# A change to a kernel

A Trainium2 kernel in raw Bass. Each change is traced through the code before it is run; then its result is given, and at the end why.

## The inputs

From the reference program:

~~~python
D_MODEL = 1024
BATCH = 1
SEQ = 256
DEPTH = 2
HEAD_DIM = 64
HEADS_PER_GROUP = 8
DILATION_GROUPS = ((128, 1), (512, 4), (2048, 16))
N_GROUPS = len(DILATION_GROUPS)
N_ATTN_HEADS = N_GROUPS * HEADS_PER_GROUP
QKV_WIDTH = N_ATTN_HEADS * HEAD_DIM
ATTN_OUT = HEADS_PER_GROUP * HEAD_DIM
CONV_WIDTH = D_MODEL
CONV_K = 3
D_FF = ((8 * D_MODEL // 3) + 127) // 128 * 128
IN_WIDTH = 3 * QKV_WIDTH + 3 * CONV_WIDTH + 2 * D_MODEL
NUM_BUCKETS = 32
MAX_DISTANCE = 2048
BLOCK = 128
N_SUB = 3
EPS = 1e-6
NEG_INF = -1e30
MLSTM_INNER = 2 * D_MODEL
MLSTM_HEADS = 4
MLSTM_HEAD_DIM = MLSTM_INNER // MLSTM_HEADS
MLSTM_CONV = 4
QKV_BLOCK = 4
MLSTM_CHUNK = 128
S5_GROUP = 16
S5_GROUPS = D_MODEL // S5_GROUP
S5_STATE = 64
S5_CHUNK = 128
DT_MIN = 0.001
DT_MAX = 0.1
D_FF_2 = 2816
N_EXPERTS = 8
TOP_K = 2
N_EVEN = (DEPTH + 1) // 2
N_ODD = DEPTH // 2
DEEPNORM_ALPHA = (2 * DEPTH) ** 0.25
DEEPNORM_BETA = (8 * DEPTH) ** -0.25
LN_EPS = 1e-5
_drawn_inputs = setup_inputs
def setup_inputs(seed=0):
    out = dict(first_inputs(seed))
    for name, value in second_inputs(seed + 1).items():
        if name != "x":
            out[name + "_2"] = value
    return out
def setup_inputs(seed=0):
    import zlib
    import numpy as np
    out = dict(_drawn_inputs(seed))
    spreads = {}
    factors = {'ada_b_2': 3.736,
     'ln_mix_g_2': 3.49,
     'ln_mix_b_2': 3.45,
     'ln_ffn_g_2': 3.708,
     'ln_ffn_b_2': 3.578,
     'mlstm_conv_b_2': 8.0,
     'mlstm_norm_w_2': 8.0,
     'mlstm_skip_2': 8.0,
     's5_lambda_re_2': 64.0,
     's5_lambda_im_2': 64.0,
     's5_b_re_2': 64.0,
     's5_b_im_2': 62.944,
     's5_c_re_2': 41.848,
     's5_c_im_2': 59.536,
     's5_log_dt_2': 60.096,
     's5_b_glu_2': 8.0}
    for name, (base, spread) in spreads.items():
        noise = np.random.default_rng([zlib.crc32(name.encode()), seed]).standard_normal(out[name].shape)
        drawn = base * np.exp(spread * noise) if base else spread * noise
        out[name] = __import__('jax').numpy.asarray(drawn.astype(out[name].dtype))
    for name, factor in factors.items():
        out[name] = (out[name] * factor).astype(out[name].dtype)
    return out
~~~

## The kernel

This version passes the check below. Parts that the changes do not touch are left out, as marked.

~~~python
from contextlib import ExitStack
import numpy as np
import concourse.bass as bass
from concourse import mybir
F32 = mybir.dt.float32
U32 = mybir.dt.uint32
I32 = mybir.dt.int32
ALU = mybir.AluOpType
ACT = mybir.ActivationFunctionType
AX = mybir.AxisListType.X
P = 128
D = 1024
S = 256
DEPTH = 2
DT = D // P
TT = S // P
FT = 22
HD = 64
HG = 8
NG = 3
# ... lines 21 to 25 left out
MT = 16
MH = 4
# ... lines 28 to 41 left out
SLOTS = 3
WIDE = 2 * FT * P
BANKS = 8
LIN = 4
NARROW = 96
class Linear:
    def __init__(self, chunks, groups, width, source, adas=0, **also):
        self.chunks, self.groups, self.width, self.source = chunks, groups, width, source
        self.adas, self.also = adas, also
        self.full, self.free = [0] * LIN, [0] * LIN
        self.at = []
        for j in range(chunks):
            row = []
            for m in range(groups):
                b = (j * groups + m) % LIN
                row.append((b, self.full[b], self.free[b]))
                self.free[b] += 1
                if m < groups - 1:
                    self.full[b] += 1
            self.at.append(row)
            if j == SLOTS - 1:
                self.per_full, self.per_free = list(self.full), list(self.free)
        self.order = [(kind, n) for n in range(max(chunks, adas))
                      for kind, many in (("ada", adas), ("main", chunks)) if n < many]
        both = bool(chunks and adas)
        self.rounds = (min(chunks, adas) if both else max(chunks, adas)) // SLOTS
        self.step = 2 if both else 1
    def counts(self):
        c = {"chunk": self.chunks + self.adas, "of " + self.source: self.chunks, **self.also}
        for b in range(LIN):
            c[f"full{b}"] = self.full[b]
            c[f"free{b}"] = self.free[b]
# ... lines 74 to 79 stand in the diff
        c[f"full{name[1:]}"] = n
        c[f"free{name[1:]}"] = n
    return c
def with_(counts, **more):
    return {**counts, **more}
def stages():
    up = lambda src, adas=0: Linear(11, 4, 32 * P, src, adas)
    down = lambda src: Linear(4, 2, 44 * P, src)
# ... lines 88 to 111 left out
    second = {
# ... lines 113 to 124 left out
        "up3": up("up_3", 12), "down3": down("down_3"),
        "s5_b": with_(uses(b0=1, b1=1, b2=1, b3=1), s5_dt=1, s5_turns=1, s5_trig=1, s5_bar=1),
        "ln1": ln,
        "s5": with_(uses(b0=DT, b1=DT, b2=DT, b3=DT, b4=DT), turns=DT, waves=DT,
                    sums=DT, back=DT, reals=DT, states=DT),
        "s5_gelu": {"y": 1, "gelu": 1},
        "glu": Linear(4, 4, 32 * P, "glu"), "ln2": ln,
        "router": with_(uses(b4=2, b5=1), top=1, ratio=1, gate=1, picked=1),
# ... lines 133 to 141 stand in the diff
class Plan:
    def __init__(self):
        self.stage, self.base, self.period = {}, {}, {}
        total = {}
        for part, times in stages():
            start, run = dict(total), dict(total)
# ... lines 148 to 154 stand in the diff
                assert period["chunk"] % SLOTS == 0
            for name in part:
                self.period[name] = period
            total = {k: start.get(k, 0) + n * times for k, n in period.items()}
        self.total = total
class Place:
    def __init__(self, plan, name, rep=0):
        self.name, self.what, self.rep = name, plan.stage[name], rep
        self.base, self.period = plan.base[name], plan.period[name]
    def of(self, signal, k=0, i=0, per=0):
        n = self.base.get(signal, 0) + k
        for reg, step in ((self.rep, self.period.get(signal, 0)), (i, per)):
            if isinstance(reg, int):
                n = n + reg * step
            elif step:
                n = reg * step + n
        return n
    def slot(self, pos, i=0, step=1):
        n = self.base.get("chunk", 0) + pos
        use = n // SLOTS
        for reg, per in ((self.rep, self.period["chunk"] // SLOTS), (i, step)):
            if isinstance(reg, int):
                use = use + reg * per
            elif per:
                use = reg * per + use
        return n % SLOTS, use
def walk(p, loop, main=None, ada=None):
    lin, do = p.what, {"main": main, "ada": ada}
    first = SLOTS * lin.step * lin.rounds
# ... lines 184 to 188 left out
    else:
        first = 0
# ... lines 191 to 193 left out
def loop_on(eng):
    def loop(times):
        with eng.Fori(0, times) as i:
            yield i
    return loop
def at(i, step, k):
    return i * step + k if not isinstance(i, int) else i * step + k
class Steps:
    def __init__(self, eng, periods):
        self.eng, self.periods = eng, periods
        self.n, self.rounds = 0, []
# ... lines 205 to 207 left out
    def count(self, but=0):
# ... lines 209 to 212 left out
    def loop(self, name, times):
        with self.eng.Fori(0, times) as i:
            start = self.n
            self.rounds.append((i, self.periods.get(name, 1)))
            yield i
            self.rounds.pop()
            self.periods[name] = self.n - start
        self.n = start + self.periods[name] * times
# ... lines 221 to 234 left out
def build(nc, dram, out, periods):
    plan = Plan()
    with ExitStack() as ctx:
        sb = lambda name, shape, dt=F32: ctx.enter_context(nc.sbuf_tensor(name, shape, dt))
        sem = lambda name: ctx.enter_context(nc.semaphore(name))
        psum = ctx.enter_context(nc.psum_tensor("psum", [P, BANKS * 512], F32))
        bank = lambda b: psum[:, b * 512:(b + 1) * 512]
        half = lambda b, k=0: psum[:, b * 512 + k * S:b * 512 + (k + 1) * S]
        ring = sb("ring", [P, SLOTS, WIDE])
        x = sb("x_t", [P, DT, S])
        h = sb("h_t", [P, DT, S])
        work = sb("work", [P, 112 * S])
        vec = sb("vec", [P, VECS])
        ident = sb("ident", [P, P])
# ... lines 249 to 270 left out
        mid, act2 = tiles(0, FT), tiles(FT, 2)
# ... lines 272 to 287 left out
        row = lambda k: work[0:MH, (12 + k) * S:(13 + k) * S] if k < 4 else work[0:MH, (76 + k) * S:(77 + k) * S]
# ... lines 289 to 308 left out
        sel, sel_gate = tiles(24, TT), tiles(26, TT)
        gate_sel = tiles(28, TT)
        acc = tiles(36, DT)
        chosen = small[:, 152:152 + TT * NE]
        chosen_t, ranks_t = work[0:NE, 30 * S:31 * S], work[0:NE, 31 * S:32 * S]
        h_tok = flat(44, 8).rearrange("p (t n) -> p t n", t=TT)
# ... lines 315 to 322 left out
        signal = {k: sem(k.replace(" ", "_")) for k in sorted(plan.total)
                  if k != "chunk" and not k.startswith("of ")}
        bank_free = [signal[f"free{b}"] for b in range(BANKS)]
        bank_full = [signal[f"full{b}"] for b in range(BANKS)]
        chunk_in = [sem(f"chunk_in{s}") for s in range(SLOTS)]
        chunk_done = [sem(f"chunk_done{s}") for s in range(SLOTS)]
# ... lines 329 to 340 left out
        dve_done = sem("dve_done")
        pool_done = sem("pool_done")
        block = ctx.enter_context(nc.Block())
        def place(name, rep=0):
            return Place(plan, name, rep)
        def reads(p, b, k=0, i=0, per=0):
            return p.of(f"free{b}", k + 1, i, per)
        def products(p, b, k=0, i=0, per=0):
            return p.of(f"full{b}", k + 1, i, per)
        def last_ada(p):
            return p.slot(p.what.order.index(("ada", p.what.adas - 1)))
        def group_end(p, j, m, i, where):
            if m == p.what.groups - 1:
# ... lines 354 to 359 stand in the diff
                             (one_hot, dram["one_hot"]), (off_mask, dram["off_mask"]),
                             (table, dram["rel_bias"]),
                             (bgate[:, :], dram["b_gates"]),
                             (iota8[:, :], dram["iota8"])):
                sp.dma_start(dst, src).then_inc(small_in, 16)
            def stream(p):
                def load(source, width):
                    def chunk(n, i, where):
                        slot, use = where
                        src = dram[source][p.of("of " + source, n, i, SLOTS)]
                        sp.wait_ge(chunk_done[slot], use + 1)
# ... lines 371 to 381 stand in the diff
                else:
                    for n in names:
                        stream(place(n))
            sp.wait_ge(y_set_act, 2)
            sp.wait_ge(y_set_dve, 2)
            sp.dma_start(out.rearrange("b (t p) d -> p (b t) d", p=P), y_tok).then_inc(stored, 16)
            sp.wait_ge(stored, 16)
        @block.tensor
        def _(pe):
            loop = loop_on(pe)
            def chunk_landed(where):
                slot, use = where
                pe.wait_ge(chunk_in[slot], use * 16 + 16)
                return slot
            def close(ins, p, j, m, slot):
                b = p.what.at[j][m][0]
                if m == p.what.groups - 1:
# ... lines 399 to 407 stand in the diff
                    slot = chunk_landed(where)
                    for m in range(lin.groups):
                        b, _, k_free = lin.at[j][m]
                        pe.wait_ge(bank_free[b], reads(p, b, k_free, i, 0 if isinstance(i, int) else lin.per_free[b]))
                        for k in range(depth):
# ... lines 413 to 421 stand in the diff
                for k in range(DT):
                    mm = pe.matmul(half(b), ones[:, :], src[:, k, :], start=(k == 0), stop=(k == DT - 1))
                mm.then_inc(signal[f"full{b}"], 1)
            def norm(p):
                pe.wait_ge(bank_free[5], reads(p, 5))
                for k in range(DT):
                    pe.wait_ge(signal["squares"], p.of("squares", k + 1))
                    mm = pe.matmul(half(5), ones[:, :], h[:, k, :], start=(k == 0), stop=(k == DT - 1))
                mm.then_inc(signal["full5"], 1)
# ... lines 431 to 442 left out
            def ffn(up, down, ready=None):
                linear(up, lambda k, n: h[:, k, :], ready)
                for b in range(LIN):
                    pe.wait_ge(bank_free[b], reads(down, b))
                linear(down, lambda k, n: mid[:, k, :])
            def v_product(p):
                for j in range(3):
                    slot = chunk_landed(p.slot(j))
                    for m in range(4):
                        b, _, k_free = p.what.at[j][m]
                        t, n = m // 2, m % 2
                        pe.wait_ge(bank_free[b], reads(p, b, k_free))
# ... lines 455 to 459 left out
            def logits(p, g):
                for n in range(HG):
# ... lines 462 to 466 left out
                    pe.matmul(o[:, P:P + S], q[:, P:S], k, start=True, stop=True)\
                        .then_inc(signal[f"full{b}"], 1)
            def mix(p, g, lp):
                for n in range(HG):
# ... lines 471 to 476 left out
                    mm.then_inc(signal[f"full{b}"], 1)
# ... lines 478 to 555 left out
            slot = chunk_landed(p.slot(0))
# ... lines 557 to 568 left out
            for t in range(TT):
                for k in range(3 * MT):
                    src = (mq, mk, mvt)[k // MT][:, k % MT, t * P:(t + 1) * P]
# ... lines 572 to 608 left out
            parts = lambda t: ((0, 0),) if t == 0 else ((P, 0), (S, 1))
# ... lines 610 to 642 left out
            for r, src in enumerate((bar_re, bar_im)):
                for f in range(DT):
# ... lines 645 to 648 left out
                    if f % 4 == 3:
                        mm.then_inc(signal[f"full{b}"], 1)
            layer_norm(place("ln1"))
            p = place("s5")
            def states_in(f):
                pe.wait_ge(signal["h"], place("ln1").of("h", f + 1))
                for j in range(4):
# ... lines 656 to 659 left out
                    mm.then_inc(signal[f"full{j}"], 1)
# ... lines 661 to 690 left out
            for t in range(TT):
                for f in range(DT):
# ... lines 693 to 696 left out
                    if f % 4 == 3:
                        mm.then_inc(signal[f"full{b}"], 1)
# ... lines 699 to 701 left out
            for t in range(TT):
                pe.transpose(psum[0:NE, 5 * 512 + t * P:5 * 512 + (t + 1) * P],
                             chosen[:, t * NE:(t + 1) * NE], ident[:, :])
            for t in range(TT):
                mm = pe.matmul(psum[0:1, 5 * 512 + S:5 * 512 + S + NE], ones[:, 0:1],
                               chosen[:, t * NE:(t + 1) * NE], start=(t == 0), stop=(t == TT - 1))
            mm.then_inc(signal["full5"], 1)
            pe.wait_ge(bank_free[5], reads(p, 5, 0) + 1)
            pe.wait_ge(bank_free[4], reads(p, 4, 1))
            for t in range(TT):
# ... lines 712 to 765 stand in the diff
                    expert(e, NARROW)
                with pe.Else():
                    expert(e, S)
            layer_norm(place("ln3"))
            p = place("store")
            pe.wait_ge(signal["h"], place("ln3").of("h", DT))
            for t in range(TT):
                for f in range(DT):
# ... lines 774 to 777 left out
                    if f % 4 == 3:
                        mm.then_inc(signal[f"full{b}"], 1)
        @block.scalar
        def _(act):
            steps = Steps(act, periods["act"])
            def evacuate(p, mine, do):
                lin = p.what
                def chunk(j, i, where):
                    for m in mine:
                        b, _, k = lin.at[j][m]
                        act.wait_ge(*group_end(p, j, m, i, where))
                        do(j, m, i, half(b)).then_inc(bank_free[b], 1)
                walk(p, loop_on(act), chunk)
            def gated(p, func, buf, bias_col=None):
                lin = p.what
                def chunk(j, i, where):
                    for m in (0, 2):
                        b, _, k = lin.at[j][m]
                        act.wait_ge(*group_end(p, j, m, i, where))
                        act.wait_ge(bank_free[b + 1], reads(p, b + 1, k, i, 0 if isinstance(i, int) else lin.per_free[b]))
                        act.activation(buf[:, m // 2, :], half(b), func).then_inc(bank_free[b], 1)
                walk(p, loop_on(act), chunk)
# ... lines 800 to 823 left out
            def mix(p, g):
                for b in range(LIN):
                    act.wait_ge(bank_free[b], reads(p, b))
                for n in range(1, HG, 2):
                    act.wait_ge(bank_full[5], products(p, 5, n // 2))
                    act.activation(prob_t[:, n, :], bank(5)[:, 0:3 * P], ACT.Copy).then_inc(bank_free[5], 1)
                act.wait_ge(bank_full[7], products(p, 7))
                act.activation(o_g[:, g, 1, :], bank(7), ACT.Copy).then_inc(bank_free[7], 1)
# ... lines 832 to 881 left out
            for t in range(TT):
                for b in (0, 2):
                    act.wait_ge(*group_end(p, 0, t * LIN + b, 0, p.slot(0)))
                    act.activation(mv[:, t, b * 512:(b + 1) * 512], bank(b), ACT.Copy).then_inc(bank_free[b], 1)
            p = place("gates")
            act.wait_ge(bank_free[5], reads(p, 5, 0) + 1)
            act.activation(row(2), row(1), ACT.Abs).then_inc(act_done, steps.one())
            act.wait_ge(act_done, steps.count())
            act.activation(row(2), row(2), ACT.Exp, scale=-1.0).then_inc(act_done, steps.one())
            act.wait_ge(act_done, steps.count())
            act.activation(row(2), row(2), ACT.Ln, bias=1.0).then_inc(signal["gate_logs"], 1)
# ... lines 893 to 912 left out
            for f in range(DT):
# ... lines 914 to 922 left out
                if f > 1:
                    act.wait_ge(bank_full[4], products(p, 4, f - 2))
                    act.activation(y_t[:, f - 2, :], half(4), ACT.Copy).then_inc(bank_free[4], 1)
                act.wait_ge(signal["waves"], p.of("waves", f + 1))
            for f in (DT - 2, DT - 1):
                act.wait_ge(bank_full[4], products(p, 4, f))
                act.activation(y_t[:, f, :], half(4), ACT.Copy).then_inc(bank_free[4], 1)
# ... lines 930 to 933 left out
            for j in range(4):
                for m in (0, 2):
                    b, _, k = p.what.at[j][m]
                    act.wait_ge(*group_end(p, j, m + 1, 0, p.slot(j)))
# ... lines 938 to 942 left out
            p = place("router")
            act.wait_ge(signal["top"], p.of("top", 1))
            act.activation(small[:, 128:130], small[:, 128:130], ACT.Exp).then_inc(signal["ratio"], 1)
            p = place("tokens")
            for b in (1, 3):
                act.wait_ge(bank_full[b], products(p, b))
# ... lines 949 to 961 stand in the diff
            p = place("store")
            for b in (1, 3):
                act.wait_ge(bank_full[b], products(p, b))
                act.activation(y_tok[:, b // 2, (b % 2) * 512:(b % 2 + 1) * 512], bank(b), ACT.Copy)\
                    .then_inc(y_set_act, 1)
        @block.vector
        def _(dve):
            steps = Steps(dve, periods["dve"])
            def loop(p):
                return lambda times: steps.loop(f"{p.name} chunks", times)
            def ada_sums(p):
                def chunk(n, i, where):
                    slot, use = where
                    dve.wait_ge(chunk_in[slot], use * 16 + 16)
# ... lines 976 to 982 left out
                    e.then_inc(chunk_done[slot], 1)
                return chunk
            def ada_next(p, col, bias_cols):
                n = 4 * p.what.adas
                slot, use = last_ada(p)
                dve.wait_ge(chunk_done[slot], use + 2)
# ... lines 989 to 991 left out
            def evacuate(p, mine, do, sums=None):
                lin = p.what
                def chunk(j, i, where):
                    for m in mine:
                        dve.wait_ge(*group_end(p, j, m, i, where))
                        do(j, m, i, half(lin.at[j][m][0])).then_inc(bank_free[lin.at[j][m][0]], 1)
                walk(p, loop(p), chunk, sums)
            def gated(p, buf, dst, sums=None):
                lin = p.what
                def chunk(j, i, where):
                    for m in (1, 3):
                        b, _, k = lin.at[j][m]
                        dve.wait_ge(*group_end(p, j, m, i, where))
                        dve.wait_ge(bank_free[b - 1], reads(p, b - 1, lin.at[j][m - 1][2], i, 0 if isinstance(i, int) else lin.per_free[b - 1]) + 1)
                        o = dst[:, at(i, 6, 2 * j + m // 2), :]
                        dve.tensor_tensor(o, buf[:, m // 2, :], half(b), ALU.mult).then_inc(bank_free[b], 1)
                walk(p, loop(p), chunk, sums)
            def add_to_x(p, scale):
                lin = p.what
                for j in range(lin.chunks):
                    for m in range(lin.groups):
                        f, b = j * lin.groups + m, lin.at[j][m][0]
                        dve.wait_ge(*group_end(p, j, m, 0, p.slot(j)))
# ... lines 1015 to 1019 left out
            def mean_square(p, b, eps):
                dve.wait_ge(bank_full[b], products(p, b))
                dve.tensor_scalar(rms[:, :], half(b), 1.0 / D, eps, ALU.mult, ALU.add).then_inc(bank_free[b], 1)
# ... lines 1023 to 1332 left out
            for n in range(MH):
                for t in range(TT):
                    c, part = t * MH + n, hn[:, t, n * 512:(n + 1) * 512]
# ... lines 1336 to 1473 left out
            for j in range(4):
                for m in (0, 2):
                    b, _, k = p.what.at[j][m]
# ... lines 1477 to 1530 left out
            dve.wait_ge(bank_full[5], products(p, 5))
# ... lines 1532 to 1539 left out
            for b in (0, 2):
                dve.wait_ge(bank_full[b], products(p, b))
                dve.tensor_copy(h_tok[:, b // 2, (b % 2) * 512:(b % 2 + 1) * 512], bank(b)).then_inc(bank_free[b], 1)
            dve.memset(listed[:, NE, :], 0.0).then_inc(dve_done, steps.one())
            p = place("router")
            dve.wait_ge(bank_full[4], products(p, 4, 1))
# ... lines 1546 to 1549 left out
            def pick(e):
                dve.wait_ge(dve_done, steps.count())
                dve.tensor_copy(now[:, :], listed[:, e, :]).then_inc(dve_done, steps.one())
                dve.wait_ge(dve_done, steps.count())
                for t in range(TT):
                    dve.tensor_scalar(sel[:, t, :], time, now[:, t:t + 1], None, ALU.is_equal).then_inc(dve_done, steps.one())
                for t in range(TT):
                    e_last = dve.tensor_scalar(sel_gate[:, t, :], time, now[:, t:t + 1],
                                               now[:, TT + t:TT + t + 1], ALU.is_equal, ALU.mult)
                    if t < TT - 1:
                        e_last.then_inc(dve_done, steps.one())
                dve.wait_ge(dve_done, steps.count())
                e_last.then_inc(signal["picked"], 1)
            pick(0)
            dve.memset(acc[:, :, :], 0.0).then_inc(dve_done, steps.one())
# ... lines 1565 to 1585 stand in the diff
                dve.scalar_tensor_tensor(x[:, f, :], acc[:, f, :], mod1[:, 5 * DT + f:5 * DT + f + 1],
                                         x[:, f, :], ALU.mult, ALU.add).then_inc(dve_done, steps.one())
            dve.wait_ge(dve_done, steps.count())
            dve.sem_inc(x_summed, 1)
            layer_norm(place("ln3"), vcol("ln_ffn_g_2", DT, DT), vcol("ln_ffn_b_2", DT, DT))
            p = place("store")
            for b in (0, 2):
                dve.wait_ge(bank_full[b], products(p, b))
                dve.tensor_copy(y_tok[:, b // 2, (b % 2) * 512:(b % 2 + 1) * 512], bank(b))\
                    .then_inc(y_set_dve, 1)
        @block.gpsimd
        def _(pool):
            steps = Steps(pool, periods["pool"])
            for b in range(BANKS):
                pool.sem_inc(signal[f"free{b}"], 1)
            for s in range(SLOTS):
                pool.sem_inc(chunk_done[s], 1)
            def load_cond(row):
                src = bass.AP(dram["cond"].tensor, row * D, [[0, P], [1, D]])
                pool.dma_start(cond[:, :], src).then_inc(signal["cond_in"], 16)
# ... lines 1606 to 1608 left out
            pool.dma_start(dram["bias_rows"], bias_row[:, 0:383]).then_inc(rows_out, 16)
            pool.wait_ge(rows_out, 16)
            src = bass.AP(dram["bias_rows"].tensor, P - 1, [[383, NG * HG], [-1, P], [1, S]])
            pool.dma_start(dram["bias_table"], src).then_inc(table_out, 16)
            pool.wait_ge(table_out, 16)
            for l in range(DEPTH):
                for g in range(NG):
# ... lines 1616 to 1623 left out
                    src = dram["bias_table"][g * HG:(g + 1) * HG].rearrange("h i j -> i h j")
                    pool.dma_start(bias[:, :, :], src).then_inc(signal["bias_in"], 16)
                slot, use = last_ada(place("qk", l))
                pool.wait_ge(chunk_done[slot], use + 2)
# ... lines 1628 to 1630 left out
            pool.dma_start(w_gate_m, dram["m_gates"]).then_inc(mgate_in, 16)
            pool.dma_start(tri, dram["tri"]).then_inc(mgate_in, 16)
            for b in range(LIN):
                pool.wait_ge(bank_free[b], reads(place("ln0"), b))
            for dst, name in ((b_re, "s5_b_re"), (b_im, "s5_b_im"), (c_re, "s5_c_re"), (c_im, "s5_c_im"),
                              (time, "time")):
                pool.dma_start(dst, dram[name]).then_inc(s5_in, 16)
# ... lines 1638 to 1650 left out
            def reals(f):
                pool.wait_ge(signal["back"], p.of("back", f + 1))
                if f:
                    pool.wait_ge(bank_full[4], products(p, 4, f - 1))
# ... lines 1655 to 1669 left out
            pool.dma_start(w_router, dram["router"]).then_inc(route_in, 16)
def by_tile(w, per_chunk):
    k, n = w.shape
    t = w.reshape(k // P, P, n // P, P).transpose(2, 1, 0, 3).reshape(n // P, P, k)
    return t.reshape(-1, per_chunk, P, k).transpose(0, 2, 1, 3).reshape(-1, P, per_chunk * k)
def paired(a, b):
    k, n = a.shape
    both = np.stack([a.reshape(k, n // P, P), b.reshape(k, n // P, P)], axis=2)
    return by_tile(both.reshape(k, 2 * n), 4)
def by_output(w):
    k, n = w.shape
    return w.T.reshape(n // 512, 4, P, k).transpose(0, 2, 1, 3).reshape(n // 512, P, 4 * k)
# ... lines 1682 to 1689 stand in the diff
    w = w.reshape(n, 32, 4, 4)
    for b in range(32):
        t[:, b, :, b, :] = w[:, b]
    return t.reshape(n, P, P).transpose(1, 0, 2).reshape(1, P, n * P)
def states(w):
    t = np.zeros((ST, 2, 64, 2, 16), w.dtype)
# ... lines 1696 to 1698 left out
def columns(v):
# ... lines 1700 to 1718 left out
def layout(a):
    qkv = 3 * VW
    cat = lambda parts: np.concatenate(parts, axis=0)
    w_in = a["w_in"]
    part = lambda l, n: w_in[l][:, qkv + n * D:qkv + (n + 1) * D]
    two = range(DEPTH)
    arrays = {
# ... lines 1726 to 1732 left out
        "down": cat([by_tile(a["ffn_w_down"][l, n], 2) for l in two for n in range(2)]),
# ... lines 1734 to 1746 left out
        "m_gates": a["mlstm_w_gates_2"][0].reshape(3 * MT, P, 2 * MH).transpose(1, 0, 2),
        "m_out": by_tile(a["mlstm_w_out_2"][0], 2),
        "up_3": paired(a["ffn_w13_2"][0][:, 0:FT * P], a["ffn_w13_2"][0][:, FT * P:]),
        "down_3": by_tile(a["ffn_w2_2"][0], 2),
        "s5_b_re": states(a["s5_b_re_2"][0]), "s5_b_im": states(a["s5_b_im_2"][0]),
        "s5_c_re": states(a["s5_c_re_2"][0].transpose(0, 2, 1)),
# ... lines 1753 to 1760 stand in the diff
def s5_states(name, v):
    return np.repeat(v.reshape(-1), 64) if name == "s5_log_dt_2" else v
def program(nc, arrays, periods):
    dram = {}
    for name, a in arrays.items():
        dram[name] = nc.dram_tensor(f"in_{name}_dram", a.shape, mybir.dt.from_np(a.dtype),
                                    kind="ExternalInput").ap()
    dram["m_v_again"] = dram["m_v"]
    dram["bias_rows"] = nc.dram_tensor("bias_rows_dram", (NG * HG, 383), F32, kind="Internal").ap()
    dram["bias_table"] = nc.dram_tensor("bias_table_dram", (NG * HG, P, S), F32, kind="Internal").ap()
# ... lines 1771 to 1782 left out
~~~

## The check

Each version is built for the chip and then run in the instruction-level simulator with its race detector on. The run must end, and the outputs must be finite and agree with the reference within bounds. A version can fail by a data race, a semaphore race, a deadlock, NaN or inf, wrong values, a read of memory that it has not written, or a refusal by the build. The simulator fills memory that was never written with NaN and refuses most reads of bytes that still belong to an earlier tile. The race detector takes semaphore waits and drains, with what follows from them, as order. Queue order serves between TensorE's matmuls and transposes, except in the row-tile case below; on another engine it does not order a compute instruction's write after an earlier compute instruction's read, whatever the distance. It also counts as data races, when nothing orders them, two engines on one PSUM bank and 32-partition quadrant, reads included; two matmuls from different row tiles of one tiling mode into one bank and quadrant; and two Pool instructions in which different Q7 cores both read or both write the same 16 partitions, the cores being counted from each operand's start partition. A wait on an engine's compute instruction covers its earlier compute instructions. Most reads of SBUF or PSUM bytes last written under another tensor's name are refused, padding included.

## Change 1, to the kernel above

~~~diff
--- before.py
+++ after.py
@@ -74,6 +74,34 @@
         if self.adas:
             c["of ada"] = self.adas
         return c
+class Rounds:
+    def __init__(self, rounds, chunks, depth, source):
+        self.rounds, self.depth, self.source = rounds, depth, source
+        self.edges = [depth * sum(chunks[:c]) * P for c in range(len(chunks) + 1)]
+        self.per_full, self.per_free = [0] * LIN, [0] * LIN
+        self.at, n = [], 0
+        for groups in chunks:
+            row = []
+            for m in range(groups):
+                b = n % LIN
+                row.append((n, b, self.per_full[b], self.per_free[b]))
+                self.per_free[b] += 1
+                if m < groups - 1:
+                    self.per_full[b] += 1
+                n += 1
+            self.at.append(row)
+        self.groups = n
+    def counts(self):
+        c = {"chunk": self.rounds * SLOTS, "of " + self.source: self.rounds}
+        for b in range(LIN):
+            c[f"full{b}"] = self.rounds * self.per_full[b]
+            c[f"free{b}"] = self.rounds * self.per_free[b]
+        return c
+class Sides:
+    def __init__(self, edges, source):
+        self.source, self.edges, self.parts = source, edges, len(edges) - 1
+    def counts(self):
+        return {"chunk": 2 * self.parts, "of " + self.source: 2, **{f"free{b}": 1 for b in range(LIN)}}
 def uses(**banks):
     c = {}
     for name, n in banks.items():
@@ -133,9 +161,9 @@
         "tokens": uses(b0=1, b1=1, b2=1, b3=1),
     }
     expert = {
-        "gather": with_(uses(b0=2, b1=2, b2=2, b3=2, b5=1), picked=1),
-        "upE": up("up_e"), "downE": Linear(4, 1, 44 * P, "down_e"),
-        "scatter": uses(b0=2, b1=2, b2=2, b3=2),
+        "gather": with_(uses(b4=2, b5=3, b6=2, b7=2), picked=1),
+        "upE": Rounds(4, (4, 4, 3), DT, "up_e"), "downE": Sides((0, 8, 15, 22), "down_e"),
+        "scatter": uses(b4=2, b5=2, b6=2, b7=2),
     }
     epilogue = {"ln3": ln, "store": uses(b0=1, b1=1, b2=1, b3=1)}
     return [(prologue, 1), (layer, DEPTH), (second, 1), (expert, NE), (epilogue, 1)]
@@ -148,7 +176,7 @@
             for name, what in part.items():
                 self.stage[name] = what
                 self.base[name] = dict(run)
-                for k, n in (what.counts() if isinstance(what, Linear) else what).items():
+                for k, n in (what.counts() if not isinstance(what, dict) else what).items():
                     run[k] = run.get(k, 0) + n
             period = {k: n - start.get(k, 0) for k, n in run.items()}
             if times > 1:
@@ -354,6 +382,12 @@
                 return chunk_done[where[0]], where[1] + 2
             b, k, _ = p.what.at[j][m]
             return bank_full[b], products(p, b, k, i, 0 if isinstance(i, int) else p.what.per_full[b])
+        def round_end(p, c, m, i, after=0):
+            n, b, k, _ = p.what.at[c][m]
+            if m == len(p.what.at[c]) - 1:
+                slot, use = p.slot(c, i)
+                return chunk_done[slot], use + after + 2
+            return bank_full[b], products(p, b, k + after * p.what.per_full[b], i, p.what.per_full[b])
         @block.sync
         def _(sp):
             for dst, src in ((x_tok, dram["x"]), (ident[:, :], dram["ident"]), (vec[:, :], dram["vec"]),
@@ -371,11 +405,31 @@
                         sp.dma_start(ring[:, slot, 0:width], src).then_inc(chunk_in[slot], 16)
                     return chunk
                 walk(p, loop_on(sp), load(p.what.source, p.what.width), load("ada", 32 * P))
+            def stream_rounds(p):
+                lin = p.what
+                with sp.Fori(0, lin.rounds) as i:
+                    src = dram[lin.source][p.of("of " + lin.source, 0, i, 1)]
+                    for c, (lo, hi) in enumerate(zip(lin.edges, lin.edges[1:])):
+                        slot, use = p.slot(c, i)
+                        sp.wait_ge(chunk_done[slot], use + 1)
+                        sp.dma_start(ring[:, slot, 0:hi - lo], src[:, lo:hi]).then_inc(chunk_in[slot], 16)
+            def stream_sides(p):
+                down = p.what
+                for side in range(2):
+                    src = dram[down.source][p.of("of " + down.source, side)]
+                    for part, (lo, hi) in enumerate(zip(down.edges, down.edges[1:])):
+                        slot, use = p.slot(side * down.parts + part)
+                        sp.wait_ge(chunk_done[slot], use + 1)
+                        sp.dma_start(ring[:, slot, 0:(hi - lo) * 512], src[:, lo * 512:hi * 512]).then_inc(chunk_in[slot], 16)
             for part, times in stages():
-                names = [n for n in part if isinstance(plan.stage[n], Linear)]
+                names = [n for n in part if not isinstance(plan.stage[n], dict)]
                 if not names:
                     continue
-                if times > 1:
+                if "upE" in names:
+                    with sp.Fori(0, times) as e:
+                        stream_rounds(place("upE", e))
+                        stream_sides(place("downE", e))
+                elif times > 1:
                     with sp.Fori(0, times) as rep:
                         for n in names:
                             stream(place(n, rep))
@@ -399,9 +453,7 @@
                     ins.then_inc(chunk_done[slot], 1)
                 else:
                     ins.then_inc(signal[f"full{b}"], 1)
-            def columns_of(width):
-                return ((0, P // 2), (P // 2, P)) if width <= NARROW else ((0, P),)
-            def linear(p, moving, ready=None, width=S):
+            def linear(p, moving, ready=None):
                 lin = p.what
                 depth = lin.width // P // lin.groups
                 def chunk(j, i, where):
@@ -413,9 +465,8 @@
                             if ready and j == 0 and m == 0:
                                 pe.wait_ge(signal["h"], ready.of("h", k + 1))
                             w = ring[:, slot, (m * depth + k) * P:(m * depth + k + 1) * P]
-                            for lo, hi in columns_of(width):
-                                mm = pe.matmul(half(b)[lo:hi, 0:width], w[:, lo:hi], moving(k, j * lin.groups + m),
-                                               start=(k == 0), stop=(k == depth - 1))
+                            mm = pe.matmul(half(b), w, moving(k, j * lin.groups + m),
+                                           start=(k == 0), stop=(k == depth - 1))
                         close(mm, p, j, m, slot)
                 walk(p, loop, chunk)
             def over_features(b, src):
@@ -712,54 +763,72 @@
                 mm = pe.transpose(psum[:, 4 * 512 + t * NE:4 * 512 + (t + 1) * NE],
                                   rms[0:NE, t * P:(t + 1) * P], ident[0:NE, 0:NE])
             mm.then_inc(signal["full4"], 1)
+            def up_rounds(p, width):
+                lin = p.what
+                columns = ((0, P // 2), (P // 2, P)) if width <= NARROW else ((0, P),)
+                with pe.Fori(0, lin.rounds) as i:
+                    for c, members in enumerate(lin.at):
+                        slot = chunk_landed(p.slot(c, i))
+                        for m, (n, b, _, k_free) in enumerate(members):
+                            pe.wait_ge(bank_free[b], reads(p, b, k_free, i, lin.per_free[b]))
+                            for k in range(lin.depth):
+                                w = ring[:, slot, (m * lin.depth + k) * P:(m * lin.depth + k + 1) * P]
+                                for lo, hi in columns:
+                                    mm = pe.matmul(half(b)[lo:hi, 0:width], w[:, lo:hi], h[:, k, 0:width],
+                                                   start=(k == 0), stop=(k == lin.depth - 1))
+                            if m == len(members) - 1:
+                                mm.then_inc(chunk_done[slot], 1)
+                            else:
+                                mm.then_inc(bank_full[b], 1)
             def expert(e, width):
                 lists = -(-width // P)
                 slots = lambda n: min(width - n * P, P)
                 p = place("gather", e)
                 pe.wait_ge(signal["picked"], p.of("picked", 0))
+                for f in range(DT):
+                    b = LIN + f % LIN
+                    pe.wait_ge(bank_free[b], reads(p, b, f // LIN))
+                    for t in range(TT):
+                        mm = pe.matmul(half(b)[:, 0:width], h_tok[:, t, f * P:(f + 1) * P],
+                                       sel[:, t, 0:width], start=(t == 0), stop=(t == TT - 1))
+                    mm.then_inc(bank_full[b], 1)
+                pe.wait_ge(bank_free[5], reads(p, 5, 2))
+                for n in range(lists):
+                    for t in range(TT):
+                        if (n, t) == (lists - 1, TT - 1):
+                            for b in range(LIN, BANKS):
+                                pe.wait_ge(bank_free[b], reads(p, b, 1) + 1)
+                        mm = pe.transpose(half(5, n)[:, t * P:(t + 1) * P],
+                                          sel_gate[:, t, n * P:(n + 1) * P], ident[:, :])
+                mm.then_inc(bank_full[5], 1)
+                up_rounds(place("upE", e), width)
+                p = place("downE", e)
+                down = p.what
                 for b in range(LIN):
                     pe.wait_ge(bank_free[b], reads(p, b))
+                for side in range(2):
+                    for part, (first, last) in enumerate(zip(down.edges, down.edges[1:])):
+                        slot = chunk_landed(p.slot(side * down.parts + part))
+                        for n in reversed(range(lists)):
+                            for k in range(first, last):
+                                mm = pe.matmul(bank(2 * side + n)[0:slots(n), :],
+                                               mid[:, k, n * P:n * P + slots(n)],
+                                               ring[:, slot, (k - first) * 512:(k - first + 1) * 512],
+                                               start=(k == 0), stop=(k == FT - 1))
+                        mm.then_inc(chunk_done[slot], 1)
+                y_side = lambda b: reads(p, b) + 1
+                p_out = place("scatter", e)
+                pe.wait_ge(bank_free[5], reads(place("gather", e), 5, 2) + 1)
                 for f in range(DT):
-                    b = f % LIN
-                    pe.wait_ge(bank_free[b], reads(p, b, f // LIN))
-                    for t in range(TT):
-                        for lo, hi in columns_of(width):
-                            mm = pe.matmul(half(b)[lo:hi, 0:width], h_tok[:, t, f * P + lo:f * P + hi],
-                                           sel[:, t, 0:width], start=(t == 0), stop=(t == TT - 1))
-                    mm.then_inc(signal[f"full{b}"], 1)
-                pe.wait_ge(bank_free[5], reads(p, 5))
-                for b in range(LIN):
-                    pe.wait_ge(bank_free[b], reads(p, b, 1) + 1)
-                for n in range(lists):
-                    for t in range(TT):
-                        mm = pe.transpose(half(5, n)[:, t * P:(t + 1) * P],
-                                          sel_gate[:, t, n * P:(n + 1) * P], ident[:, :])
-                mm.then_inc(signal["full5"], 1)
-                linear(place("upE", e), lambda k, n: h[:, k, 0:width], width=width)
-                p = place("downE", e)
-                for b in range(LIN):
-                    pe.wait_ge(bank_free[b], reads(p, b))
-                for j in range(4):
-                    slot = chunk_landed(p.slot(j))
-                    side, part, depth = j // 2, j % 2, FT // 2
-                    for n in reversed(range(lists)):
-                        for k in range(depth):
-                            mm = pe.matmul(bank(2 * side + n)[0:slots(n), :],
-                                           mid[:, part * depth + k, n * P:n * P + slots(n)],
-                                           ring[:, slot, k * 512:(k + 1) * 512],
-                                           start=(part == 0 and k == 0), stop=(part == 1 and k == depth - 1))
-                    mm.then_inc(chunk_done[slot], 1)
-                p = place("scatter", e)
-                for b in range(LIN):
-                    pe.wait_ge(bank_free[b], reads(p, b))
-                pe.wait_ge(bank_free[5], reads(place("gather", e), 5, 0) + 1)
-                for f in range(DT):
-                    b = f % LIN
-                    pe.wait_ge(bank_free[b], reads(p, b, f // LIN))
+                    b, side = LIN + f % LIN, f // LIN
+                    if f % LIN == 0:
+                        for n in range(lists):
+                            pe.wait_ge(bank_free[2 * side + n], y_side(2 * side + n))
+                    pe.wait_ge(bank_free[b], reads(p_out, b, f // LIN))
                     for n in range(lists):
                         mm = pe.matmul(half(b), y_pos[0:slots(n), n, f * P:(f + 1) * P], gate_sel[0:slots(n), n, :],
                                        start=(n == 0), stop=(n == lists - 1))
-                    mm.then_inc(signal[f"full{b}"], 1)
+                    mm.then_inc(bank_full[b], 1)
             with pe.Fori(0, NE) as e:
                 many = pe.value_load(count[0:1, bass.ds(e, 1)], min_val=0, max_val=S)
                 with pe.If(many <= NARROW):
@@ -949,13 +1018,21 @@
                 act.activation(h_tok[:, b // 2, (b % 2) * 512:(b % 2 + 1) * 512], bank(b), ACT.Copy).then_inc(bank_free[b], 1)
             for e in steps.loop("expert", NE):
                 p = place("gather", e)
-                for f in range(1, DT, 2):
-                    act.wait_ge(bank_full[f % LIN], products(p, f % LIN, f // LIN))
-                    act.activation(h[:, f, :], half(f % LIN), ACT.Copy).then_inc(bank_free[f % LIN], 1)
-                gated(place("upE", e), ACT.Silu, act2)
+                for f in range(0, DT, 2):
+                    b = LIN + f % LIN
+                    act.wait_ge(bank_full[b], products(p, b, f // LIN))
+                    act.activation(h[:, f, :], half(b), ACT.Copy).then_inc(bank_free[b], 1)
+                p = place("upE", e)
+                lin = p.what
+                with act.Fori(0, lin.rounds // 2) as i:
+                    for c, members in enumerate(lin.at):
+                        for m, (n, b, _, k) in enumerate(members):
+                            act.wait_ge(*round_end(p, c, m, i))
+                            act.activation(mid[:, at(i, lin.groups, n), :], half(b), ACT.Silu).then_inc(bank_free[b], 1)
                 p = place("downE", e)
                 for side in range(2):
-                    act.wait_ge(*group_end(p, 2 * side + 1, 0, 0, p.slot(2 * side + 1)))
+                    slot, use = p.slot((side + 1) * p.what.parts - 1)
+                    act.wait_ge(chunk_done[slot], use + 2)
                     act.activation(y_pos[:, 1, side * 512:(side + 1) * 512], bank(2 * side + 1),
                                    ACT.Copy).then_inc(bank_free[2 * side + 1], 1)
             layer_norm(place("ln3"))
@@ -1565,21 +1642,31 @@
             scale_x()
             for e in steps.loop("expert", NE):
                 p = place("gather", e)
-                for f in range(0, DT, 2):
-                    dve.wait_ge(bank_full[f % LIN], products(p, f % LIN, f // LIN))
-                    dve.tensor_copy(h[:, f, :], half(f % LIN)).then_inc(bank_free[f % LIN], 1)
-                dve.wait_ge(bank_full[5], products(p, 5))
+                for f in range(1, DT, 2):
+                    b = LIN + f % LIN
+                    dve.wait_ge(bank_full[b], products(p, b, f // LIN))
+                    dve.tensor_copy(h[:, f, :], half(b)).then_inc(bank_free[b], 1)
+                dve.wait_ge(bank_full[5], products(p, 5, 2))
                 dve.tensor_copy(gate_sel[:, :, :], bank(5)).then_inc(bank_free[5], 1)
-                gated(place("upE", e), act2, mid)
+                p = place("upE", e)
+                lin = p.what
+                for i in steps.loop("upE rounds", lin.rounds // 2):
+                    for c, members in enumerate(lin.at):
+                        for m, (n, b, _, k) in enumerate(members):
+                            dve.wait_ge(*round_end(p, c, m, i, lin.rounds // 2))
+                            o = mid[:, at(i, lin.groups, n), :]
+                            dve.tensor_tensor(o, o, half(b), ALU.mult).then_inc(bank_free[b], 1)
+                pick(at(e, 1, 1))
                 p = place("downE", e)
                 for side in range(2):
-                    dve.wait_ge(*group_end(p, 2 * side + 1, 0, 0, p.slot(2 * side + 1)))
+                    slot, use = p.slot((side + 1) * p.what.parts - 1)
+                    dve.wait_ge(chunk_done[slot], use + 2)
                     dve.tensor_copy(y_pos[:, 0, side * 512:(side + 1) * 512], bank(2 * side)).then_inc(bank_free[2 * side], 1)
-                pick(at(e, 1, 1))
                 p = place("scatter", e)
                 for f in range(DT):
-                    dve.wait_ge(bank_full[f % LIN], products(p, f % LIN, f // LIN))
-                    dve.tensor_tensor(acc[:, f, :], acc[:, f, :], half(f % LIN), ALU.add).then_inc(bank_free[f % LIN], 1)
+                    b = LIN + f % LIN
+                    dve.wait_ge(bank_full[b], products(p, b, f // LIN))
+                    dve.tensor_tensor(acc[:, f, :], acc[:, f, :], half(b), ALU.add).then_inc(bank_free[b], 1)
             for b in range(LIN):
                 dve.wait_ge(bank_free[b], reads(place("ln3"), b))
             for f in range(DT):
@@ -1682,8 +1769,6 @@
 def by_row(w):
     k, n = w.shape
     return w.reshape(k // P, P, n // 512, 512).transpose(2, 1, 0, 3).reshape(n // 512, P, k // P * 512)
-def in_halves(w):
-    return w.reshape(w.shape[0], P, 2, -1).transpose(0, 2, 1, 3).reshape(2 * w.shape[0], P, -1)
 def block_diagonal(w):
     n = w.shape[0] // 32
     t = np.zeros((n, 32, 4, 32, 4), w.dtype)
@@ -1753,8 +1838,8 @@
         "s5_c_im": states(a["s5_c_im_2"][0].transpose(0, 2, 1)),
         "glu": paired(a["s5_w_glu_2"][0][:, 0:D], a["s5_w_glu_2"][0][:, D:]),
         "router": a["moe_router_2"][0].reshape(DT, P, NE).transpose(1, 0, 2),
-        "up_e": cat([paired(w[:, 0:FT * P], w[:, FT * P:]) for w in a["moe_w13_2"][0]]),
-        "down_e": cat([in_halves(by_row(w)) for w in a["moe_w2_2"][0]]),
+        "up_e": cat([by_tile(w, FT // 2) for w in a["moe_w13_2"][0]]),
+        "down_e": cat([by_row(w) for w in a["moe_w2_2"][0]]),
         **shape_tables(),
     }
     return {k: np.ascontiguousarray(v) for k, v in arrays.items()}
~~~

### Trace

1. The hunks, in order.
- `Rounds` and `Sides` are added: counts for chunk, full and free.
- The expert plan changes: gather and scatter move to banks 4-7, upE is 4 rounds of chunks (4, 4, 3), downE has edges (0, 8, 15, 22).
- `Plan` now accepts any stage that is not a dict.
- `round_end` is added: (semaphore, value) of a group in a round.
- The sync engine gets `stream_rounds` and `stream_sides`, into ring slots.
- `linear` loses `width`.
- TensorE: new gather, `up_rounds`, down and scatter.
- ScalarE: `h` for even f, silu straight into `mid`, `y_pos` list 1.
- VectorE: `h` for odd f, in-place multiply on `mid`, `pick` moved earlier, `acc` added from banks 4-7.
- `in_halves` goes; `up_e` and `down_e` are laid out anew.

2. Layout. `by_tile(w, FT // 2)` on 5632 columns gives 44 tiles, so 4 rows of 11 tiles. Rounds 0-1 are gate tiles 0-21, rounds 2-3 up tiles 0-21. Row length is 11*1024 = 11264, and `edges` = 0, 4096, 8192, 11264. `by_row` gives 2 rows of 22*512 per expert, cut at 4096, 7680, 11264 floats. The largest piece, 4096, fits `WIDE` = 5632. The `of` counts 4 and 2 per expert match 32 and 16 rows. This closes.

3. Ring. Chunks per expert are 12 + 6 = 18, so the assert on `SLOTS` holds and the rep step is 6 uses. `p.slot(c, i)` adds i to use, since a round is exactly 3 chunks. `chunk_done` starts at 1, so the sync wait `use + 1` and the finished value `use + 2` are right. Downs use positions 0-5; the readers wait on positions 2 and 5, which are the last parts of each side.

4. Up banks. `n % LIN` gives banks 0-3, 0-3, 0-2. `per_free` = 3,3,3,2. Chunk ends are n = 3, 7, 10, so `per_full` = 3,3,2,0. TensorE waits base + k_free + 1 + i*per_free. For round 0, bank 0, n = 0 it needs base+1; for round 3, n = 8, it needs base+2+1+9 = base+12, eleven earlier reads plus the initial one. VectorE's `after` = 2 adds 2*per_full or 2 uses, matching rounds 2 and 3. Could ScalarE and VectorE increments on one `bank_free` mix? Each product on a bank waits for every earlier read of that bank, so the increments are serial. This closes.

5. `mid`. ScalarE writes `mid[11*i+n]` in round i from bank n%4 and increments that bank's free. VectorE multiplies the same tile in round i+2, after a product whose matmul waited for that free count. The read after write is therefore ordered through TensorE. `o` serves as input and output over exactly the same elements, with one PSUM input, which is legal. Down waits `reads(p, b)` for banks 0-3, so all multiplies are complete before `mid` is read.

6. Gather. f = 0..7 uses banks 4-7 twice, with waits `reads(p, b, f // LIN)`. ScalarE takes banks 4 and 6, VectorE 5 and 7. The transposes are the third use of bank 5: TensorE waits `reads(p, 5, 2)` and VectorE `products(p, 5, 2)`, agreeing with `b5=3`. Before the last transpose TensorE waits base+3 on each of banks 4-7, so `h` is complete before upE. No cycle appears: those reads need only gather products.

7. `pick(at(e, 1, 1))` now precedes the down copies. It rewrites `sel` and `sel_gate`, which TensorE reads in gather. VectorE has by then waited for up products from later TensorE instructions, and a wait covers the engine's earlier ones. The earlier read of `now` ended in `picked`, which TensorE waited for before gather. This closes.

8. Narrow experts. `width` 96 leaves columns 96-255 of a bank stale, yet readers take the whole half. The results land in columns of `h` and `mid` that the 96-wide matmuls do not read. Column halves 0-63 and 64-127 are column tiles, not row tiles, each in its own quadrants. The unused list-1 banks are still read once each, matching `Sides.counts`.

9. Down and scatter. List n, side s goes to bank 2s+n; `start` is on k = 0 and `stop` on k = 21. Scatter waits `y_side` = base+2 on the right banks, `reads(gather, 5, 2) + 1` = base+4 for `gate_sel` (three reads plus the initial one), and `reads(p_out, b, f // LIN)`. Side 1 copies into `y_pos` touch other bytes than side 0 matmuls read.

10. `acc`. In scatter VectorE does `dve.tensor_tensor(acc[:, f, :], ...).then_inc(bank_free[b], 1)`, now with b in 4-7. Across experts, the next gather's waits on banks 4-7 and VectorE's later waits on its products order the next addition. What orders the reads after the expert loop? The kept lines are `for b in range(LIN):` / `dve.wait_ge(bank_free[b], reads(place("ln3"), b))`, on banks 0-3. With scatter on banks 0-3 these waited for the additions themselves. Now the last increments of banks 0-3 come from the down copies of expert 7, before scatter, so all four waits may be met before any addition ends.

11. Tracing expert 7: additions f = 0..3 increment free4..free7. TensorE waits for those before products f = 4..7, and VectorE waits for these products, so `acc[0..3]` is ordered. Additions f = 4..7 increment free4..free7 again, and no wait VectorE performs before its next instructions asks for that count. Then `dve.scalar_tensor_tensor(x[:, f, :], acc[:, f, :], ...)` reads `acc[4..7]`. The lines stand together: no `dve_done` wait lies between, and the additions do not increment `dve_done`.

12. Does VectorE queue order serve? The Trainium skill, VectorE page, states that the pipeline flush does not make a same-engine read after write safe and that a semaphore is needed; it also measured that one intervening op removes the stale read. Here several ops lie between. The chip may therefore give right numbers, but the check counts waits and drains as order, granting queue order to TensorE only. The read of `acc[:, 4..7]` stays unordered with its write.

13. Weighing. Layout, ring, banks and counts close, and no deadlock or unwritten operand is found. The one fault is the stale bank set in the waits after the expert loop, present on every schedule since no wait that VectorE passes before it reads `acc` names those increments. The forecast is a data race reported on `acc` at the final add into `x`. The remaining doubt is whether the detector grants VectorE read-after-write order at that distance.

Verdict before the run: it fails with a data race (chance of passing: 12 in 100).

### Result

The version failed with a data race.

~~~text
RaceCondition: Single-core race (core 0)
READ(work) without proper synchronization with prior op WRITE(work) which is DVE instruction #1800, but this READ is only synchronized with DVE instructions through #1799.
Prior Instruction I-10214 : DVE TensorTensor wait:S[full4]>=R[DVE_tmp_10211] out=[dt.float32@work_set+10240:[[28672, 128], [1, 256]]] in=[dt.float32@work_set+10240:[[28672, 128], [1, 256]], dt.float32@psum_set+2048:[[4096, 128], [1, 256]]] op=AluOpType.add  update:S[free4]++1
Current Instruction I-10237 : DVE TensorScalarPtr out=[dt.float32@x_t_set+1024:[[2048, 128], [1, 256]]] in=[dt.float32@work_set+10240:[[28672, 128], [1, 256]], dt.float32@mod1_set+44:[[48, 128], [1, 1]], dt.float32@x_t_set+1024:[[2048, 128], [1, 256]]] op0=AluOpType.mult reverse0=False op1=AluOpType.add reverse1=False apply_transpose=False is_tensor_scalar_addr=False is_scalar_tensor_tensor=True is_tensor_tensor_scan=False negate_second_output=False  update:S[dve_done]++1
~~~

## Trying a fix

Steps 10 and 11 found this fault. Address `work_set+10240` is tile 40, `acc[:, 4, :]`; I-10214 adds it from bank 4 and raises `free4`. I-10237 reads it unordered. The waits after the expert loop must name banks 4 to 7.

~~~diff
--- before.py
+++ after.py
@@ -1668,5 +1668,5 @@
                     dve.wait_ge(bank_full[b], products(p, b, f // LIN))
                     dve.tensor_tensor(acc[:, f, :], acc[:, f, :], half(b), ALU.add).then_inc(bank_free[b], 1)
-            for b in range(LIN):
+            for b in range(LIN, BANKS):
                 dve.wait_ge(bank_free[b], reads(place("ln3"), b))
             for f in range(DT):
~~~

The base of `ln3` holds every read of banks 4 to 7 through expert 7, so the four waits demand the increments of the last additions. Those additions already follow the down copies through TensorE, so dropping banks 0 to 3 loses no order. All awaited increments precede the waits, so no deadlock should arise. The remaining risk is a second fault in `ln3` or `store` that the message hid. Chance of passing: 92 in 100.

The patched version passed the check.

The run confirms the cause: with `range(LIN, BANKS)` the race is gone, and no second fault shows in `ln3` or `store`. It does not show what a chip does, as the patched version was not run on one. For the check the patch cures the fault. It names four waits in place of four and gives up no part of the change. One reason given before the run is too broad. When expert 7 takes the `NARROW` branch, `lists` is 1 and its scatter waits for banks 0 and 2 only, so its additions do not follow ScalarE's copies out of banks 1 and 3, and the patched waits no longer name those copies either. The final reads of `acc` do not need them; what follows in `ln3` rests on left-out lines and on the passing run.

## Why change 1 failed

The deciding rule is in the check's text: waits and drains give order, and queue order serves between TensorE's matmuls and transposes, except in the row-tile case. Before the change the same four waits named the additions themselves, whose `then_inc` went to free0..free3, so the unchanged loop protected all of `acc`.

On the chip (not run) harm is unlikely. The Trainium skill's VectorE page denies that the pipeline flush protects such a read, but measured one intervening op as enough. Seven lie between here: additions f = 5..7 and final adds f = 0..3.

On a chip. Only the checker objects to this; by the code and the pages no harm to the result on a chip follows (not run).

The trace in hindsight. Step 10 decided it by asking what orders the `acc` reads after the loop; step 11 narrowed it to `acc[4..7]`. Both hold. Recounted and right: row edges 4096, 8192, 11264; `per_free` 3,3,3,2 and `per_full` 3,3,2,0; base+12 for bank 0 in round 3; base+4 for `gate_sel`. The result settles step 13's doubt: the detector grants no order to that read after write at this distance on VectorE. The patched version keeps every other changed line and passes, which agrees with the closures of steps 2 to 9 in the simulator.

To carry over. When a change moves the last writers of an accumulator to other PSUM banks, check that each later wait which stood for those writes by way of a bank's free count names the new banks, also where the wait is an unchanged line after the loop.
